# A change to a kernel

A Trainium2 kernel in Tile. Each change is traced through the code before it is run; then its result is given, and at the end why.

## The inputs

From the reference program:

~~~python
D_MODEL = 1024
BATCH = 1
SEQ = 128
DEPTH = 4
DEC_BATCH = 1
DEC_SEQ = 512
PAST_LEN = 128
GRID_W = 64
N_MIXERS = 4
N_FNET = (DEPTH + 3) // 4
N_ATTN = (DEPTH + 2) // 4
N_POOL = (DEPTH + 1) // 4
N_GMLP = DEPTH // 4
N_GROUPS = 4
GROUP_W = D_MODEL // N_GROUPS
HEAD_DIM = 128
N_Q_HEADS = D_MODEL // HEAD_DIM
N_KV_HEADS = 2
Q_PER_KV = N_Q_HEADS // N_KV_HEADS
Q_W = N_Q_HEADS * HEAD_DIM
KV_W = N_KV_HEADS * HEAD_DIM
QKV_W = Q_W + 2 * KV_W
Q_BLOCK = 128
ROPE_THETA = 10000.0
POOL_HALF = (1, 2, 4, 8)
CHUNK = 128
GMLP_W = 2 * D_MODEL
GMLP_GROUPS = 4
GMLP_GW = GMLP_W // GMLP_GROUPS
D_FF = ((8 * D_MODEL // 3 + 127) // 128) * 128
ALPHA = (2 * DEPTH) ** 0.25
BETA = (8 * DEPTH) ** -0.25
LN_EPS = 1e-6
kernel_name = "hybrid_diffusion_prefix_trunk_step"
F32 = jnp.float32
~~~

The reference program's inputs, by name, type and shape:

~~~text
x_prompt: float32 [1, 128, 1024]
x_sample: float32 [1, 512, 1024]
cache_k: float32 [1, 1, 128, 2, 128]
cache_v: float32 [1, 1, 128, 2, 128]
c: float32 [1, 1024]
c_ctx: float32 [1024]
w_mod: float32 [4, 1024, 6144]
b_mod: float32 [4, 6144]
ln_g: float32 [4, 2, 1024]
ln_b: float32 [4, 2, 1024]
ffn_w_up: float32 [4, 1024, 5632]
ffn_conv_w: float32 [4, 3, 2816]
ffn_conv_b: float32 [4, 2816]
ffn_w_down: float32 [4, 2816, 1024]
fnet_w_o: float32 [1, 1024, 1024]
attn_w_qkv: float32 [1, 1024, 1536]
attn_q_norm: float32 [1, 128]
attn_k_norm: float32 [1, 128]
attn_w_o: float32 [1, 1024, 1024]
pool_w: float32 [1, 4, 256, 256]
pool_scale: float32 [1, 1024]
gmlp_w_in: float32 [1, 1024, 4096]
gmlp_b_in: float32 [1, 4096]
gmlp_ln_g: float32 [1, 2048]
gmlp_ln_b: float32 [1, 2048]
gmlp_w_s: float32 [1, 4, 128, 128]
gmlp_b_s: float32 [1, 4, 128]
gmlp_w_o: float32 [1, 2048, 1024]
~~~

## The kernel

This version passes the check below.

~~~python
import math
from contextlib import ExitStack
import numpy as np
import concourse.bass as bass
import concourse.tile as tile
from concourse import mybir
F32 = mybir.dt.float32
F32R = mybir.dt.float32r
AF = mybir.ActivationFunctionType
ALU = mybir.AluOpType
AX = mybir.AxisListType
D = 1024
NK = 8
TS = 512
TP = 128
T = TS + TP
DEPTH = 4
DFF = 2816
NJ = DFF // 128
ALPHA = (2 * DEPTH) ** 0.25
EPS = 1e-6
EPS_POST = EPS / (ALPHA * ALPHA)
NQ = 8
NKV = 2
POOL_HALF = (1, 2, 4, 8)
NGRP = 4
GMW = 2 * D
HALVES = ((0, 256), (256, 640))
HW = 384
SEGS = (((0, 256, 0),), ((256, 512, 0), (512, 640, 1)))
FFN_CHUNKS = ((0, 7), (7, 14), (14, 22))
SKEW = 5
KEEP = 5
HSKEW = 8
VSKEW = 2
BAND_RANGE = ((0, 136), (120, 264), (248, 392), (376, 512), (512, 640))
BAND_KIND = (0, 1, 1, 2, 3)
LNT = 5
BG = 1.0
V_LNG = 0
V_LNB = V_LNG + DEPTH * 2 * NK
V_BMOD = V_LNB + DEPTH * 2 * NK
V_CW = V_BMOD + DEPTH * 48
V_CB = V_CW + DEPTH * 3 * NJ
V_PS = V_CB + DEPTH * NJ
V_BU = V_PS + NK
V_QG = V_BU + 16
V_KG = V_QG + 1
V_C = V_KG + 1
V_CC = V_C + NK
V_N = V_CC + NK
class Kern:
    def __init__(self, ctx, tc, a, upto=None, dbg=None):
        self.tc, self.nc, self.a = tc, tc.nc, a
        self.upto, self.dbg = upto, dbg
        self.n = 0
        P = lambda name, bufs, **kw: ctx.enter_context(tc.tile_pool(name=name, bufs=bufs, **kw))
        self.cp = P("cp", 1)
        self.actp = P("actp", 16)
        self.hlp = P("hlp", 6)
        self.rawp = P("rawp", 4)
        self.tmpp = P("tmpp", 7)
        self.smp = P("smp", 2)
        PS = bass.MemoryType.PSUM
        self.mmp = P("mmp", 4, space=PS)
        self.bcp = P("bcp", 3, space=PS)
        self.stp = P("stp", 1, space=PS)
    def nm(self, s):
        self.n += 1
        return f"{s}{self.n}"
    def act(self, shape=(128, 2, T), dt=F32R):
        return self.actp.tile(list(shape), dt, tag="act", name=self.nm("act"))
    def tmp(self, shape, dt=F32):
        return self.tmpp.tile(list(shape), dt, tag="tmp", name=self.nm("tmp"))
    def raw(self, shape):
        return self.rawp.tile(list(shape), F32, tag="raw", name=self.nm("raw"))
    def small(self, tag, shape, bufs=2):
        return self.smp.tile(list(shape), F32, tag=tag, name=self.nm(tag), bufs=bufs)
    def mm(self, shape=(128, 512)):
        return self.mmp.tile(list(shape), F32, tag="mm", name=self.nm("mm"))
    def bc(self, shape=(128, 512)):
        return self.bcp.tile(list(shape), F32, tag="bc", name=self.nm("bc"))
    def st(self, shape):
        return self.stp.tile(list(shape), F32, tag="st", name=self.nm("st"))
    def load(self, dst, src):
        self.nc.sync.dma_start(dst, src)
    def unit(self, src, shape, e=None):
        nc = self.nc
        r = self.raw(shape)
        self.load(r, src)
        hl = self.hlp.tile([128, 2] + list(shape[1:]), F32R, tag="hl", name=self.nm("hl"))
        nc.scalar.copy(hl[:, 0], r)
        (e or nc.vector).tensor_sub(hl[:, 1], r, hl[:, 0])
        return hl
    def split(self, dst, src):
        self.nc.scalar.copy(dst[:, 0], src)
        self.nc.vector.tensor_sub(dst[:, 1], src, dst[:, 0])
    def mm3(self, out, lhs, rhs, start, stop):
        t = self.nc.tensor
        t.matmul(out, lhs[0], rhs[0], start=start, stop=False)
        t.matmul(out, lhs[0], rhs[1], start=False, stop=False)
        t.matmul(out, lhs[1], rhs[0], start=False, stop=stop)
    def vec(self, col, n=1):
        return self.vecs[:, col:col + n]
    def consts(self):
        nc, a = self.nc, self.a
        cp = self.cp
        self.vecs = cp.tile([128, V_N], F32, name="vecs")
        self.load(self.vecs, a["vecs"])
        idt = self.raw([128, 128])
        self.load(idt, a["ident"])
        self.identr = cp.tile([128, 128], F32R, name="identr")
        nc.scalar.copy(self.identr, idt)
        self.ident = self.identr[:, :].bitcast(F32)
        self.onesD = cp.tile([128, 1], F32, name="onesD")
        nc.vector.memset(self.onesD, 1.0 / D)
        self.ones1 = cp.tile([128, 1], F32, name="ones1")
        nc.vector.memset(self.ones1, 1.0)
        self.onesH = cp.tile([128, 1], F32, name="onesH")
        nc.vector.memset(self.onesH, 1.0 / 128)
        self.mhalf = cp.tile([128, 8], F32, name="mhalf")
        nc.vector.memset(self.mhalf, -0.5)
        self.x = cp.tile([128, NK, T], F32, name="x")
        self.cond = cp.tile([128, NK, 2], F32, name="cond")
        nc.scalar.activation(self.cond[:, :, 0], self.vec(V_C, NK), AF.Silu)
        nc.scalar.activation(self.cond[:, :, 1], self.vec(V_CC, NK), AF.Silu)
        self.condr = cp.tile([128, NK, 4], F32R, name="condr")
        nc.scalar.copy(self.condr[:, :, 0:2], self.cond)
        nc.vector.tensor_sub(self.condr[:, :, 2:4], self.cond, self.condr[:, :, 0:2])
        self.sel = cp.tile([4, 2], F32, name="sel")
        nc.vector.tensor_add(self.sel, self.ident[0:4, 0:2], self.ident[0:4, 2:4])
        self.cbc = cp.tile([128, 2, D], F32, name="cbc")
        for g in range(2):
            for i in range(2):
                ps = self.mm()
                for k in range(4):
                    nc.tensor.matmul(ps[:, 128 * k:128 * k + 128], self.cond[:, 4 * i + k, g:g + 1].to_broadcast([128, 128]),
                                     self.ident, start=True, stop=True)
                nc.scalar.copy(self.cbc[:, g, 512 * i:512 * i + 512], ps)
        self.bgq, self.bgf = [], 0.0
        self.mod = [cp.tile([128, 6, NK, 2], F32, name=f"mod{i}") for i in range(DEPTH)]
    def mod_post(self, L, ft, n, ps):
        nc = self.nc
        ch, kt = divmod(ft, NK)
        dst = self.mod[L][:, ch, kt:kt + n, :]
        nc.vector.tensor_tensor(out=dst, in0=ps, in1=self.vec(V_BMOD + 48 * L + ft, n).unsqueeze(2)
                                .to_broadcast([128, n, 2]), op=ALU.add)
        if ch in (1, 4):
            nc.vector.tensor_scalar(out=dst, in0=dst, scalar1=1.0, scalar2=None, op0=ALU.add)
        elif ch in (2, 5):
            nc.vector.tensor_scalar(out=dst, in0=dst, scalar1=1.0 / ALPHA, scalar2=None, op0=ALU.mult)
    def mod_mv(self, fb):
        nc = self.nc
        us = [self.unit(self.a["wmod0"][fb, i], [128, 2, 512]) for i in range(4)]
        ps = self.mm([4, 512])
        for k in range(NK):
            for p in range(2):
                nc.tensor.matmul(ps, self.condr[:, k, :], us[k // 2][:, p, k % 2], start=(k == 0 and p == 0),
                                 stop=(k == NK - 1 and p == 1))
        sb = self.tmp([4, 512])
        nc.scalar.copy(sb, ps)
        pt = self.st([128, 4, 2])
        for i in range(4):
            nc.tensor.matmul(pt[:, i, :], sb[:, 128 * i:128 * i + 128], self.sel, start=True, stop=True)
        self.mod_post(0, 4 * fb, 4, pt)
    def mod_dve(self, L, f0, f1):
        nc = self.nc
        acc = self.small("macc", [128, f1 - f0, 2, 2], bufs=1)
        for f in range(f0, f1):
            r = self.raw([128, D])
            self.load(r, self.a["wmod"][L - 1, f])
            for i in range(2):
                sl = slice(512 * i, 512 * i + 512)
                for g in range(2):
                    nc.vector.scalar_tensor_tensor(out=self.bc(), in0=r[:, sl], scalar=1.0, in1=self.cbc[:, g, sl],
                                                   op0=ALU.mult, op1=ALU.mult, accum_out=acc[:, f - f0, g, i:i + 1])
                yield
        nc.vector.tensor_add(acc[:, :, :, 0], acc[:, :, :, 0], acc[:, :, :, 1])
        for f in range(f0, f1, NK):
            self.mod_post(L, f, NK, acc[:, f - f0:f - f0 + NK, :, 0])
    def bg(self, n):
        self.bgf += n
        n = int(self.bgf)
        self.bgf -= n
        while n > 0 and self.bgq:
            try:
                next(self.bgq[0])
                n -= 1
            except StopIteration:
                self.bgq.pop(0)
    def bg_all(self):
        while self.bgq:
            self.bg(100)
    def m(self, L, ch, kt, g):
        return self.mod[L][:, ch, kt, g:g + 1]
    def sums_new(self, half):
        w = HALVES[half][1] - HALVES[half][0]
        if w <= 256:
            t = self.tmp([128, 2, w])
            return t[:, 0], t[:, 1], []
        return self.tmp([128, w]), self.tmp([128, w]), []
    def sums_add(self, S, z, t=None, scale=None, bias=None, pool=True):
        nc = self.nc
        s1, s2, seen = S
        src, kw = (z, {}) if t is None else (t, dict(scale=scale, bias=bias))
        if not seen:
            nc.scalar.activation(s2, src, AF.Square, **kw)
            seen.extend([z, None, pool])
            return
        sq = self.small("lnt", [128, z.shape[1]], LNT)
        nc.scalar.activation(sq, src, AF.Square, **kw)
        nc.gpsimd.tensor_add(s1, z, seen[0] if seen[0] is not None else s1)
        self.sums_end(S)
        seen[0], seen[1] = None, sq
    def sums_end(self, S):
        if S[2][1] is not None:
            (self.nc.gpsimd if S[2][2] else self.nc.vector).tensor_add(S[1], S[1], S[2][1])
            S[2][1] = None
    def ln_stats(self, S, half, eps):
        nc, v = self.nc, self.nc.vector
        a, b = HALVES[half]
        nt = (b - a) // 128
        S[2][2] = False
        self.sums_end(S)
        st = self.st([128, 2, 3])
        for q in range(2):
            for t in range(nt):
                nc.tensor.matmul(st[:, q, t:t + 1], S[q][:, 128 * t:128 * t + 128], self.onesD, start=True, stop=True)
        cv = self.small("lnv", [128, 2, 3])
        w = self.small("lnw", [128, 3])
        n = slice(0, nt)
        v.tensor_copy(cv[:, 0, n], st[:, 0, n])
        nc.scalar.activation(w[:, n], st[:, 0, n], AF.Square)
        v.tensor_sub(w[:, n], st[:, 1, n], w[:, n])
        v.tensor_scalar(out=w[:, n], in0=w[:, n], scalar1=0.0, scalar2=eps, op0=ALU.max, op1=ALU.add)
        nc.gpsimd.tensor_tensor(out=cv[:, 1, n], in0=w[:, n], in1=self.mhalf[:, n], op=ALU.pow)
        out = []
        for i in range(2):
            ps = self.bc()
            for t in range(nt):
                nc.tensor.matmul(ps[:, 128 * t:128 * t + 128], cv[:, i, t:t + 1].to_broadcast([128, 128]), self.ident,
                                 start=True, stop=True)
            out.append(ps[:, 0:b - a])
        return out
    def ln1(self, MU, R, L, which, half, k, S=None):
        nc = self.nc
        a, b = HALVES[half]
        z = self.x[:, k, a:b]
        scale = self.vec(V_LNG + 16 * L + 8 * which + k)
        bias = self.vec(V_LNB + 16 * L + 8 * which + k)
        t = self.small("lnt", [128, b - a], LNT)
        nc.vector.tensor_sub(t, z, MU)
        nc.vector.tensor_mul(t, t, R)
        nc.scalar.activation(z, t, AF.Identity, scale=scale, bias=bias)
        if S is not None:
            self.sums_add(S, z, t, scale, bias, pool=False)
    def ln2(self, MU, R, L, ch, half, k, box):
        nc = self.nc
        a, b = HALVES[half]
        t = self.small("lnt", [128, b - a], LNT)
        nc.vector.tensor_sub(t, self.x[:, k, a:b], MU)
        nc.vector.tensor_mul(t, t, R)
        hf = box.get("hf")
        if hf is not None:
            dst = hf[k // 2][:, k % 2, a:b]
        elif half == 0:
            dst = box["h32"][:, k, :]
        else:
            dst = t
        for s0, s1, g in SEGS[half]:
            sl = slice(s0 - a, s1 - a)
            nc.scalar.activation(dst[:, sl], t[:, sl], AF.Identity, scale=self.m(L, ch + 1, k, g), bias=self.m(L, ch, k, g))
        if half == 1 and hf is None:
            h = box["h"][k]
            nc.scalar.copy(h[:, 0, a:b], t)
            (nc.gpsimd if k % 2 else nc.vector).tensor_sub(h[:, 1, a:b], t, h[:, 0, a:b])
    def late(self, box):
        a, b = HALVES[0]
        for k in range(NK):
            self.split(box["h"][k][:, :, a:b], box["h32"][:, k, :])
    def evac(self, ps, L, ch, m, half, gate=None):
        nc = self.nc
        a, _ = HALVES[half]
        for s0, s1, g in SEGS[half]:
            sc = self.m(L, ch, m, g) if gate is None else gate[:, m, g:g + 1]
            nc.vector.scalar_tensor_tensor(out=self.x[:, m, s0:s1], in0=ps[:, s0 - a:s1 - a], scalar=sc,
                                           in1=self.x[:, m, s0:s1], op0=ALU.mult, op1=ALU.add)
    def project(self, gs, units, L, ch, after):
        ws = {}
        for half in range(2):
            S = self.sums_new(half)
            a, b = HALVES[half]
            for m in (range(NK) if half == 0 else range(NK - 1, -1, -1)):
                if half == 0 or m < NK - KEEP:
                    ws[m] = units(m)
                ps = self.mm([128, b - a])
                n = len(gs)
                for i in range(n):
                    self.mm3(ps, ws[m](i), (gs[i][:, 0, a:b], gs[i][:, 1, a:b]), i == 0, i == n - 1)
                self.evac(ps, L, ch, m, half)
                self.sums_add(S, self.x[:, m, a:b])
            after(half, S)
    def new_h(self):
        return [self.act() for _ in range(NK)]
    def up_mm(self, hs, w, half):
        a, b = HALVES[half]
        ps = self.mm([128, b - a])
        for k in range(NK):
            self.mm3(ps, (w[:, 0, k], w[:, 1, k]), (hs[k][:, 0, a:b], hs[k][:, 1, a:b]), k == 0, k == NK - 1)
        return ps
    def up_mm32(self, h32, w):
        a, b = HALVES[0]
        ps = self.mm([128, b - a])
        for k in range(NK):
            self.nc.tensor.matmul(ps, w[:, k, :], h32[:, k, :], start=k == 0, stop=k == NK - 1)
        return ps
    def raw_unit(self, src, shape=(128, NK, 128)):
        r = self.raw(shape)
        self.load(r, src)
        return r
    def ffn_a(self, ap, ps, half):
        nc = self.nc
        if half == 0:
            nc.scalar.copy(ap[:, 1:257], ps)
        else:
            nc.scalar.copy(ap[:, 257:513], ps[:, 0:256])
            nc.scalar.copy(ap[:, 514:642], ps[:, 256:384])
    def ffn_g(self, L, j, ap, bA, bB):
        nc = self.nc
        cw = lambda i: self.vec(V_CW + (3 * L + i) * NJ + j)
        c = self.tmp([128, 641])
        nc.scalar.activation(c, ap[:, 0:641], AF.Identity, scale=cw(0), bias=self.vec(V_CB + L * NJ + j))
        for i in (1, 2):
            nc.vector.scalar_tensor_tensor(out=c, in0=ap[:, i:i + 641], scalar=cw(i), in1=c, op0=ALU.mult, op1=ALU.add)
        nc.scalar.activation(c, c, AF.Gelu_apprx_tanh)
        g = self.tmp([128, T])
        nc.vector.tensor_mul(g[:, 0:256], c[:, 0:256], bA)
        nc.vector.tensor_mul(g[:, 256:512], c[:, 256:512], bB[:, 0:256])
        nc.vector.tensor_mul(g[:, 512:640], c[:, 513:641], bB[:, 256:384])
        o = self.act()
        self.split(o, g)
        return o
    def pads(self, ap):
        for c in (0, 513, 642):
            self.nc.gpsimd.memset(ap[:, c:c + 1], 0.0)
    def ffn(self, L, box, side, after):
        nc, a = self.nc, self.a
        hs, h32 = box["h"], box["h32"]
        gs = {}
        def wu(i):
            return self.unit(a["wup"][L, i], [128, NK, 128])
        def skew():
            held = []
            for j in range(SKEW):
                t = self.act([128, T + 3 + 256], F32)
                self.pads(t)
                self.ffn_a(t, self.up_mm32(h32, self.raw_unit(a["wup"][L, 2 * j])), 0)
                nc.scalar.copy(t[:, T + 3:T + 259], self.up_mm32(h32, self.raw_unit(a["wup"][L, 2 * j + 1])))
                held.append(t)
            self.late(box)
            for j in range(SKEW):
                t = held[j]
                wa, wb = wu(2 * j), wu(2 * j + 1)
                self.ffn_a(t, self.up_mm(hs, wa, 1), 1)
                bB = self.up_mm(hs, wb, 1)
                gs[j] = self.ffn_g(L, j, t, t[:, T + 3:T + 259], bB)
        def up(j):
            wa, wb = wu(2 * j), wu(2 * j + 1)
            ap = self.tmp([128, T + 3])
            self.pads(ap)
            self.ffn_a(ap, self.up_mm(hs, wa, 0), 0)
            self.bg(BG)
            self.ffn_a(ap, self.up_mm(hs, wa, 1), 1)
            self.bg(BG)
            bA = self.up_mm(hs, wb, 0)
            self.bg(BG)
            bB = self.up_mm(hs, wb, 1)
            self.bg(BG)
            gs[j] = self.ffn_g(L, j, ap, bA, bB)
        def down_unit(k0, k1):
            def f(m):
                w = self.unit(a["wdn"][L, m, :, k0:k1, :], [128, k1 - k0, 128])
                return lambda i: (w[:, 0, i], w[:, 1, i])
            return f
        def down(k0, k1, last):
            us = down_unit(k0, k1)
            g = [gs[j] for j in range(k0, k1)]
            if last:
                self.project(g, us, L, 5, after)
                return
            for m in range(NK):
                w = us(m)
                for half in range(2):
                    x0, x1 = HALVES[half]
                    ps = self.mm([128, x1 - x0])
                    for i in range(k1 - k0):
                        self.mm3(ps, w(i), (g[i][:, 0, x0:x1], g[i][:, 1, x0:x1]), i == 0, i == k1 - k0 - 1)
                    self.evac(ps, L, 5, m, half)
                    self.bg(BG)
        pend = None
        for ci, (k0, k1) in enumerate(FFN_CHUNKS):
            if ci == 0:
                skew()
            for j in range(max(k0, SKEW), k1):
                up(j)
                side(j)
                if pend is not None and j == k0:
                    down(*pend, False)
                    pend = None
            pend = (k0, k1)
        self.bg_all()
        down(*pend, True)
    def boundary(self, L, which, box):
        def after(half, S):
            MU, R = self.ln_stats(S, half, EPS_POST)
            if L == DEPTH - 1 and which == 1:
                a, b = HALVES[half]
                for k in range(NK):
                    self.ln1(MU, R, L, which, half, k)
                    self.load(self.a["y"][:, k, a:b], self.x[:, k, a:b])
                return
            nL, ch = (L, 3) if which == 0 else (L + 1, 0)
            if half == 0:
                if which == 1 and nL == 2:
                    box["hf"] = [self.act([128, 2, T], F32) for _ in range(NK // 2)]
                else:
                    box["h"] = self.new_h()
                    box["h32"] = self.hlp.tile([128, NK, 256], F32, tag="hl", name=self.nm("h32"))
            S = self.sums_new(half)
            for k in range(NK):
                self.ln1(MU, R, L, which, half, k, S)
            MU, R = self.ln_stats(S, half, EPS)
            for k in range(NK):
                self.ln2(MU, R, nL, ch, half, k, box)
        return after
    def fnet(self, after):
        nc, a = self.nc, self.a
        xn = [[self.act([128, 5, 256]) for _ in range(2)] for _ in range(NGRP)]
        for t in range(5):
            xt = self.raw([128, D])
            self.load(xt, a["xtok"][:, t, :])
            bs = self.small("bs", [128, 2, 6])
            nc.vector.bn_stats(bs[:, 0, :], xt[:, 0:512])
            nc.vector.bn_stats(bs[:, 1, :], xt[:, 512:1024])
            mv = self.small("mv", [128, 2])
            nc.vector.bn_aggr(mv, bs)
            r = self.small("r0", [128, 2])
            nc.vector.tensor_scalar(out=r[:, 0:1], in0=mv[:, 1:2], scalar1=EPS, scalar2=None, op0=ALU.add)
            nc.gpsimd.tensor_tensor(out=r[:, 1:2], in0=r[:, 0:1], in1=self.mhalf[:, 0:1], op=ALU.pow)
            nc.vector.tensor_scalar(out=xt, in0=xt, scalar1=mv[:, 0:1], scalar2=r[:, 1:2],
                                    op0=ALU.subtract, op1=ALU.mult)
            for g in range(NGRP):
                nc.scalar.copy(xn[g][0][:, t, :], xt[:, 256 * g:256 * g + 256])
                nc.vector.tensor_sub(xn[g][1][:, t, :], xt[:, 256 * g:256 * g + 256], xn[g][0][:, t, :])
        F = [self.unit(a["dft_t"][:, 2 * i:2 * i + 2, :], [128, 2, 512]) for i in range(2)]
        Fp = self.unit(a["dft_p"], [128, 128])
        for fb in (2, 0, 3, 1):
            self.mod_mv(fb)
        CS = self.unit(a["dft_c"], [128, 2, 2, 256])
        self.load(self.x, a["xT"])
        o = []
        for g in range(NGRP):
            A = []
            for kt in range(2):
                k = 2 * g + kt
                sl = slice(128 * kt, 128 * kt + 128)
                ps = self.mm()
                for t in range(4):
                    self.mm3(ps, (xn[g][0][:, t, sl], xn[g][1][:, t, sl]),
                             (F[t // 2][:, 0, t % 2], F[t // 2][:, 1, t % 2]), t == 0, t == 3)
                pp = self.bc([128, 128])
                self.mm3(pp, (xn[g][0][:, 4, sl], xn[g][1][:, 4, sl]), (Fp[:, 0], Fp[:, 1]), True, True)
                at = self.tmp([128, T])
                sc = [self.m(0, 1, k, i) for i in range(2)]
                nc.scalar.activation(at[:, 0:257], ps[:, 0:257], AF.Identity, scale=sc[0])
                nc.scalar.activation(at[:, 257:322], pp[:, 0:65], AF.Identity, scale=sc[1])
                nc.scalar.activation(at[:, 322:577], ps[:, 257:512], AF.Identity, scale=sc[0])
                nc.scalar.activation(at[:, 577:640], pp[:, 65:128], AF.Identity, scale=sc[1])
                for c, gr, n in ((0, 0, TS), (257, 1, TP)):
                    nc.vector.scalar_tensor_tensor(out=at[:, c:c + 1], in0=self.m(0, 0, k, gr), scalar=math.sqrt(n),
                                                   in1=at[:, c:c + 1], op0=ALU.mult, op1=ALU.add)
                hl = self.act()
                self.split(hl, at)
                A.append(hl)
            for lt in range(2):
                ls = slice(128 * lt, 128 * lt + 128)
                out = self.tmp([128, T])
                P, Q = self.mm(), self.mm()
                for kt in range(2):
                    self.mm3(P[:, 0:322], (CS[:, 0, 0, kt, ls], CS[:, 1, 0, kt, ls]),
                             (A[kt][:, 0, 0:322], A[kt][:, 1, 0:322]), kt == 0, kt == 1)
                for kt in range(2):
                    self.mm3(Q[:, 0:318], (CS[:, 0, 1, kt, ls], CS[:, 1, 1, kt, ls]),
                             (A[kt][:, 0, 322:640], A[kt][:, 1, 322:640]), kt == 0, kt == 1)
                qs = self.small("lnt", [128, 318], LNT)
                nc.scalar.copy(qs, Q[:, 0:318])
                for base, n, p0, q0 in ((0, TS, 0, 0), (512, TP, 257, 255)):
                    h = n // 2
                    p1, q = P[:, p0 + 1:p0 + h], qs[:, q0:q0 + h - 1]
                    nc.scalar.copy(out[:, base:base + 1], P[:, p0:p0 + 1])
                    nc.scalar.copy(out[:, base + h:base + h + 1], P[:, p0 + h:p0 + h + 1])
                    nc.vector.tensor_sub(out[:, base + 1:base + h], p1, q)
                    nc.vector.tensor_add(out[:, base + h + 1:base + n][:, ::-1], p1, q)
                hl = self.act()
                self.split(hl, out)
                o.append(hl)
        for fb in range(4, 10):
            self.mod_mv(fb)
        def us(m):
            w = self.unit(a["wfo"][m], [128, NK, 128])
            return lambda i: (w[:, 0, i], w[:, 1, i])
        self.project(o, us, 0, 2, after)
    def attention(self, box, after):
        nc, a = self.nc, self.a
        hs, h32 = box["h"], box["h32"]
        kq = [self.act([128, 2, T], F32) for _ in range((NKV + NQ) // 2)]
        msq = self.smp.tile([128, NKV + NQ, 5], F32, tag="msq", name="msq", bufs=1)
        inv = self.smp.tile([128, NKV + NQ, 5], F32, tag="rq", name="rq", bufs=1)
        wi = lambda i: a["wqk"][NQ + i if i < NKV else i - NKV]
        dst = lambda i: kq[i // 2][:, i % 2, :]
        def head(i, half, ps):
            x0, x1 = HALVES[half]
            sq = self.tmp([128, HW])[:, 0:x1 - x0]
            nc.scalar.activation(sq, ps, AF.Square)
            nc.scalar.activation(dst(i)[:, x0:x1], ps, AF.Identity, scale=self.vec(V_KG if i < NKV else V_QG))
            n = (x1 - x0) // 128
            st = self.mm([128, 3])
            for t in range(n):
                nc.tensor.matmul(st[:, t:t + 1], sq[:, 128 * t:128 * t + 128], self.onesH, start=True, stop=True)
            nc.vector.tensor_scalar(out=msq[:, i, x0 // 128:x1 // 128], in0=st[:, 0:n], scalar1=EPS, scalar2=None,
                                    op0=ALU.add)
        def rope(x):
            t = self.tmp([128, TS])
            for p in (0, 32, 64, 96):
                q = p ^ 32
                self.load(t[p:p + 32, :], x[q:q + 32, 0:TS])
            nc.vector.tensor_mul(t, t, sin)
            nc.gpsimd.tensor_mul(x[:, 0:TS], x[:, 0:TS], cos)
            nc.vector.tensor_add(x[:, 0:TS], x[:, 0:TS], t)
        for i in range(HSKEW):
            head(i, 0, self.up_mm32(h32, self.raw_unit(wi(i))))
        self.late(box)
        for i in range(HSKEW):
            head(i, 1, self.up_mm(hs, self.unit(wi(i), [128, NK, 128]), 1))
        cos = self.tmp([128, TS])
        self.load(cos, a["cos"])
        sin = self.tmp([128, TS])
        self.load(sin, a["sin"])
        cr = self.raw([128, 2, 256])
        self.load(cr, a["cache"])
        K = []
        kp = self.small("kp", [128, 2, 128], 1)
        for kv in range(NKV):
            kr = dst(kv)
            r = inv[:, kv, :]
            nc.gpsimd.tensor_tensor(out=r, in0=msq[:, kv, :], in1=self.mhalf[:, 0:5], op=ALU.pow)
            R = [self.mm(), self.mm([128, 128])]
            for t in range(5):
                nc.tensor.matmul(R[t // 4][:, 128 * (t % 4):128 * (t % 4) + 128],
                                 r[:, t:t + 1].to_broadcast([128, 128]), self.ident, start=True, stop=True)
            nc.vector.tensor_mul(kr[:, 0:TS], kr[:, 0:TS], R[0])
            nc.vector.tensor_mul(kp[:, kv], kr[:, TS:T], R[1])
            self.load(a["new_k"][kv], kp[:, kv])
            rope(kr)
            hl = self.act()
            self.split(hl[:, :, 0:TS], kr[:, 0:TS])
            self.split(hl[:, :, TS:T], cr[:, 0, 128 * kv:128 * kv + 128])
            K.append(hl)
        V = [self.act([128, 5, 256]) for _ in range(2)]
        vp = self.small("vp", [128, 256], 1)
        wv = [self.unit(a["wv"][:, 4 * i:4 * i + 4, :], [128, 4, 256]) for i in range(2)]
        for t in range(5):
            ps = self.mm([128, 256])
            for k in range(NK):
                sl = slice(128 * t, 128 * t + 128)
                self.mm3(ps, (hs[k][:, 0, sl], hs[k][:, 1, sl]), (wv[k // 4][:, 0, k % 4], wv[k // 4][:, 1, k % 4]),
                         k == 0, k == NK - 1)
            if t < 4:
                nc.scalar.copy(V[0][:, t, :], ps)
                nc.vector.tensor_sub(V[1][:, t, :], ps, V[0][:, t, :])
            else:
                nc.scalar.copy(vp, ps)
                self.load(a["new_v"], vp)
        nc.scalar.copy(V[0][:, 4, :], cr[:, 1])
        nc.vector.tensor_sub(V[1][:, 4, :], cr[:, 1], V[0][:, 4, :])
        for i in range(NKV, NKV + NQ):
            if i >= HSKEW:
                w = self.unit(wi(i), [128, NK, 128])
                for half in range(2):
                    head(i, half, self.up_mm(hs, w, half))
            nc.gpsimd.tensor_tensor(out=inv[:, i, :], in0=msq[:, i, :], in1=self.mhalf[:, 0:5], op=ALU.pow)
            nc.vector.tensor_scalar(out=inv[:, i, :], in0=inv[:, i, :], scalar1=1.0 / math.sqrt(128.0), scalar2=None,
                                    op0=ALU.mult)
            rope(dst(i))
        def softmax(parts, c, p):
            n = len(parts)
            mx = self.small("mx", [128, 4], 4)
            sm = self.small("sm", [128, 4], 4)
            for i, s in enumerate(parts):
                nc.vector.reduce_max(mx[:, i:i + 1], s, axis=AX.X)
            if n > 1:
                nc.vector.tensor_max(mx[:, 0:1], mx[:, 0:1], mx[:, 1:2])
            nc.vector.tensor_scalar(out=mx[:, 3:4], in0=mx[:, 0:1], scalar1=c, scalar2=-1.0, op0=ALU.mult, op1=ALU.mult)
            o = 0
            for i, s in enumerate(parts):
                w = s.shape[1]
                nc.scalar.activation(p[:, o:o + w], s, AF.Exp, bias=mx[:, 3:4], scale=c, accum_out=sm[:, i:i + 1])
                o += w
            if n > 1:
                nc.vector.tensor_add(sm[:, 0:1], sm[:, 0:1], sm[:, 1:2])
            nc.vector.reciprocal(sm[:, 3:4], sm[:, 0:1])
            dg = self.small("dg", [128, 128])
            nc.vector.tensor_scalar(out=dg, in0=self.ident, scalar1=sm[:, 3:4], scalar2=None, op0=ALU.mult)
            return dg
        o = []
        for h in range(NQ):
            kv = h // (NQ // NKV)
            ks = slice(128 * kv, 128 * kv + 128)
            qh = dst(NKV + h)
            oh = self.act()
            self.split(oh[:, :, 0:TS], qh[:, 0:TS])
            sp = self.mm([128, 128])
            nc.tensor.matmul(sp, qh[:, TS:T], kp[:, kv], start=True, stop=True)
            p = self.tmp([128, T])
            dg = softmax([sp], inv[:, NKV + h, 4:5], p)
            T1 = self.bc([128, 128])
            nc.tensor.matmul(T1, p[:, 0:128], dg, start=True, stop=True)
            nc.scalar.copy(p[:, 128:256], T1)
            po = self.bc([128, 128])
            nc.tensor.matmul(po, vp[:, ks], p[:, 128:256], start=True, stop=True)
            nc.scalar.copy(oh[:, 0, TS:T], po)
            nc.vector.tensor_sub(oh[:, 1, TS:T], po, oh[:, 0, TS:T])
            for qp in range(2):
                pt = [self.act([128, 5, 256]) for _ in range(2)]
                for ti in range(2):
                    t = 2 * qp + ti
                    sl = slice(128 * t, 128 * t + 128)
                    s = [self.mm([128, 320]) for _ in range(2)]
                    for i in range(2):
                        self.mm3(s[i], (oh[:, 0, sl], oh[:, 1, sl]),
                                 (K[kv][:, 0, 320 * i:320 * i + 320], K[kv][:, 1, 320 * i:320 * i + 320]), True, True)
                    p = self.tmp([128, T])
                    dg = softmax(s, inv[:, NKV + h, t:t + 1], p)
                    qs = slice(128 * ti, 128 * ti + 128)
                    for k0, k1 in ((0, 4), (4, 5)):
                        Tp = self.bc([128, k1 - k0, 128])
                        for kt in range(k0, k1):
                            nc.tensor.matmul(Tp[:, kt - k0, :], p[:, 128 * kt:128 * kt + 128], dg, start=True, stop=True)
                        nc.scalar.copy(pt[0][:, k0:k1, qs], Tp)
                        nc.vector.tensor_sub(pt[1][:, k0:k1, qs], Tp, pt[0][:, k0:k1, qs])
                po = self.bc([128, 256])
                for kt in range(5):
                    self.mm3(po, (V[0][:, kt, ks], V[1][:, kt, ks]), (pt[0][:, kt, :], pt[1][:, kt, :]), kt == 0, kt == 4)
                os = slice(256 * qp, 256 * qp + 256)
                nc.scalar.copy(oh[:, 0, os], po)
                nc.vector.tensor_sub(oh[:, 1, os], po, oh[:, 0, os])
            o.append(oh)
        def us(m):
            w = self.unit(a["wao"][m], [128, NK, 128])
            return lambda i: (w[:, 0, i], w[:, 1, i])
        self.project(o, us, 1, 2, after)
    def pool(self, box, after):
        nc, a = self.nc, self.a
        hf = box["hf"]
        gate = self.smp.tile([128, NK, 2], F32, tag="pgate", name="pgate", bufs=1)
        nc.vector.tensor_tensor(out=gate, in0=self.mod[2][:, 2, :, :],
                                in1=self.vec(V_PS, NK).unsqueeze(2).to_broadcast([128, NK, 2]), op=ALU.mult)
        w = [self.raw_unit(a["wpool"][i], [128, 2, 2, 256]) for i in range(2)]
        u = [self.act([128, D], F32) for _ in range(5)]
        for ts in ((0, 1), (2, 3, 4)):
            for i in range(2):
                for t in ts:
                    ps = self.mm()
                    for gi in range(2):
                        for kt in range(2):
                            nc.tensor.matmul(ps[:, 256 * gi:256 * gi + 256], hf[2 * i + gi][:, kt, 128 * t:128 * t + 128],
                                             w[i][:, gi, kt, :], start=(gi == 0 and kt == 0), stop=(gi == 1 and kt == 1))
                    nc.scalar.copy(u[t][:, 512 * i:512 * i + 512], ps)
        zero = self.tmp([1, 512], F32R)
        nc.vector.tensor_scalar(out=zero, in0=self.cbc[0:1, 0, 0:512], scalar1=0.0, scalar2=None, op0=ALU.mult)
        band = [self.act([128, 2, 4, 144], F32) for _ in range(2)]
        for i in range(2):
            self.load(band[i], a["band"][i])
        for half in range(2):
            x0, x1 = HALVES[half]
            S = self.sums_new(half)
            for m in range(NK):
                ps = self.mm([128, x1 - x0])
                nc.tensor.matmul(ps, zero[:, 0:128], zero[:, 0:x1 - x0], start=True, stop=False)
                for t in range(5):
                    lo, hi = BAND_RANGE[t]
                    c0, c1 = max(lo, x0), min(hi, x1)
                    if c0 >= c1:
                        continue
                    off = 128 * t - 8
                    nc.tensor.matmul(ps[:, c0 - x0:c1 - x0], u[t][:, 128 * m:128 * m + 128],
                                     band[m // 4][:, (m // 2) % 2, BAND_KIND[t], c0 - off:c1 - off], start=False,
                                     stop=(t == 4 or BAND_RANGE[t + 1][0] >= x1))
                self.evac(ps, 2, 2, m, half, gate)
                self.sums_add(S, self.x[:, m, x0:x1])
            after(half, S)
    def gmlp(self, box, after):
        nc, a = self.nc, self.a
        hs, h32 = box["h"], box["h32"]
        v0 = [self.tmp([128, 5, 128]) for _ in range(2)]
        v = [None] + [self.act([128, 5, 256], F32) for _ in range(7)]
        def vt(f, t):
            return v0[f][:, t, :] if f < 2 else v[f // 2][:, t, 128 * (f % 2):128 * (f % 2) + 128]
        stats = self.tmp([128, 5, 9, 6])
        def v_post(fb, t, ps, bias):
            z = self.tmp([128, 512])
            nc.vector.tensor_add(z, ps, bias)
            for f, i, n in (((0, 0, 1), (1, 1, 1), (2, 2, 2)) if fb == 0 else ((4 * fb, 0, 2), (4 * fb + 2, 2, 2))):
                d = vt(f, t) if n == 1 else v[f // 2][:, t, :]
                nc.scalar.activation(d, z[:, 128 * i:128 * i + 128 * n], AF.Gelu_apprx_tanh)
                nc.vector.bn_stats(stats[:, t, (f + 2) // 2 if f > 1 else f, :], d)
        def v_bias(fb):
            bias = self.tmp([128, 512])
            self.load(bias, a["gbc"][:, 0, fb])
            return bias
        for fb in range(VSKEW):
            ps = [self.mm(), self.mm()]
            for i in range(4):
                w = self.raw_unit(a["wgv"][fb, i], [128, 2, 512])
                for k in (2 * i, 2 * i + 1):
                    for t in range(2):
                        nc.tensor.matmul(ps[t], h32[:, k, 128 * t:128 * t + 128], w[:, k % 2], start=k == 0, stop=k == NK - 1)
            bias = v_bias(fb)
            for t in range(2):
                v_post(fb, t, ps[t], bias)
        self.late(box)
        for fb in range(4):
            w = [self.unit(a["wgv"][fb, i], [128, 2, 512]) for i in range(4)]
            bias = v_bias(fb)
            for t in range(2 if fb < VSKEW else 0, 5):
                sl = slice(128 * t, 128 * t + 128)
                ps = self.mm()
                for k in range(NK):
                    self.mm3(ps, (hs[k][:, 0, sl], hs[k][:, 1, sl]), (w[k // 2][:, 0, k % 2], w[k // 2][:, 1, k % 2]),
                             k == 0, k == NK - 1)
                v_post(fb, t, ps, bias)
        mv = self.smp.tile([128, 5, 2], F32, tag="vmv", name="vmv", bufs=1)
        rv = self.smp.tile([128, 5], F32, tag="vrv", name="vrv", bufs=1)
        for t in range(5):
            nc.vector.bn_aggr(mv[:, t, :], stats[:, t])
        nc.vector.tensor_scalar(out=rv, in0=mv[:, :, 1], scalar1=EPS, scalar2=None, op0=ALU.add)
        rv2 = self.smp.tile([128, 5], F32, tag="vrv2", name="vrv2", bufs=1)
        nc.gpsimd.tensor_tensor(out=rv2, in0=rv, in1=self.mhalf[:, 0:5], op=ALU.pow)
        wsT = self.tmp([128, 4, 128])
        self.load(wsT, a["wsT"])
        bsb = self.tmp([128, 4, 128])
        self.load(bsb, a["bsb"])
        gs = []
        def chain(k0, k1, last):
            g = gs[k0:k1]
            def us2():
                box = {}
                def us(m):
                    if m % 2 == 0 or m // 2 not in box:
                        box[m // 2] = self.unit(a["wgo"][m // 2, :, :, k0:k1, :], [128, 2, k1 - k0, 128])
                    w = box[m // 2]
                    return lambda i: (w[:, 0, m % 2, i], w[:, 1, m % 2, i])
                return us
            us = us2()
            if last:
                self.project(g, us, 3, 2, after)
                return
            for m in range(NK):
                w = us(m)
                for half in range(2):
                    x0, x1 = HALVES[half]
                    ps = self.mm([128, x1 - x0])
                    for i in range(k1 - k0):
                        self.mm3(ps, w(i), (g[i][:, 0, x0:x1], g[i][:, 1, x0:x1]), i == 0, i == k1 - k0 - 1)
                    self.evac(ps, 3, 2, m, half)
        bounds = {1: (0, 1), 2: (1, 2), 4: (2, 4), 8: (4, 8), 12: (8, 12), 16: (12, 16)}
        for f in range(16):
            gr = f // 4
            if f % 2 == 0:
                if f % 4 == 0:
                    lg, lb = self.tmp([128, 512]), self.tmp([128, 512])
                    self.load(lg, a["gbc"][:, 1, gr])
                    self.load(lb, a["gbc"][:, 2, gr])
                cs = slice(256 * ((f // 2) % 2), 256 * ((f // 2) % 2) + 256)
                for t in range(5):
                    if f == 0:
                        parts = [(vt(i, t), slice(128 * i, 128 * i + 128)) for i in range(2)]
                    else:
                        parts = [(v[f // 2][:, t, :], cs)]
                    for x, c in parts:
                        nc.vector.scalar_tensor_tensor(out=x, in0=x, scalar=mv[:, t, 0:1], in1=lg[:, c],
                                                       op0=ALU.subtract, op1=ALU.mult)
                        nc.vector.scalar_tensor_tensor(out=x, in0=x, scalar=rv2[:, t:t + 1], in1=lb[:, c],
                                                       op0=ALU.mult, op1=ALU.add)
            wu = self.unit(a["wgu"][f], [128, NK, 128])
            u = self.tmp([128, T])
            for half in range(2):
                x0, x1 = HALVES[half]
                ps = self.up_mm(hs, wu, half)
                nc.scalar.activation(u[:, x0:x1], ps, AF.Gelu_apprx_tanh, bias=self.vec(V_BU + f))
            s1, s2 = self.mm([128, 4, 128]), self.mm([128, 1, 128])
            for t in range(5):
                dst = s1[:, t, :] if t < 4 else s2[:, 0, :]
                nc.tensor.matmul(dst, vt(f, t), wsT[:, gr, :], start=True, stop=True)
            g32 = self.tmp([128, 5, 128])
            nc.vector.tensor_tensor(out=g32[:, 0:4, :], in0=s1, in1=bsb[:, gr:gr + 1, :].to_broadcast([128, 4, 128]),
                                    op=ALU.add)
            nc.vector.tensor_tensor(out=g32[:, 4:5, :], in0=s2, in1=bsb[:, gr:gr + 1, :], op=ALU.add)
            gf = g32.rearrange("p a b -> p (a b)")
            nc.vector.tensor_mul(gf, gf, u)
            hl = self.act()
            self.split(hl, gf)
            gs.append(hl)
            if f + 1 in bounds:
                chain(*bounds[f + 1], f == 15)
    def dump(self):
        for k in range(NK):
            self.load(self.a["y"][:, k, :], self.x[:, k, :])
    def build(self):
        self.consts()
        prev = None
        for L in range(DEPTH):
            box = {}
            after = self.boundary(L, 0, box)
            if L == 0:
                self.fnet(after)
            else:
                [None, self.attention, self.pool, self.gmlp][L](prev, after)
            if self.upto == (L, 0):
                return self.dump()
            prev = {}
            nxt = L + 1
            def side(j, nxt=nxt, L=L):
                if L == 0 and j in (5, 6):
                    self.mod_mv(j + 5)
                if j == 6 and nxt < DEPTH:
                    self.bgq += [self.mod_dve(nxt, 16 * i, 16 * i + 16) for i in range(3)]
            self.ffn(L, box, side, self.boundary(L, 1, prev))
            if self.upto == (L, 1):
                return self.dump()
def _c(a):
    return np.ascontiguousarray(a)
def _fm(a):
    a = a.reshape(a.shape[:-1] + (a.shape[-1] // 128, 128))
    return np.moveaxis(a, -1, 0)
def _tables():
    f32 = np.float32
    t = {}
    def dft_seq(n):
        k = np.arange(n)
        ang = 2 * np.pi * (np.outer(k, k) % n) / n
        c, s = np.cos(ang) / np.sqrt(n), np.sin(ang) / np.sqrt(n)
        return np.concatenate([c[:, :n // 2 + 1], s[:, 1:n // 2]], 1)
    t["dft_t"] = dft_seq(512).reshape(4, 128, 512).transpose(1, 0, 2).astype(f32)
    t["dft_p"] = dft_seq(128).astype(f32)
    k = np.arange(256)
    ang = 2 * np.pi * (np.outer(k, k) % 256) / 256
    cs = np.stack([np.cos(ang), np.sin(ang)]) / 16.0
    t["dft_c"] = cs.reshape(2, 2, 128, 256).transpose(2, 0, 1, 3).astype(f32)
    t["ident"] = np.eye(128, dtype=f32)
    inv = (f32(10000.0) ** (-np.arange(32, dtype=f32) / f32(32))).astype(f32)
    pos = np.arange(512)
    row, col = (pos // 64).astype(f32), (pos % 64).astype(f32)
    cos, sin = np.zeros((128, 512)), np.zeros((128, 512))
    for d in range(128):
        h, r = divmod(d, 64)
        q, i = divmod(r, 32)
        a = ((row if h == 0 else col) * inv[i]).astype(f32).astype(np.float64)
        cos[d] = np.cos(a)
        sin[d] = (-1 if q == 0 else 1) * np.sin(a)
    t["cos"], t["sin"] = cos.astype(f32), sin.astype(f32)
    band = np.zeros((4, 4, 128, 144))
    for g, w in enumerate(POOL_HALF):
        for kind, (o, n) in enumerate(((0, 512), (128, 512), (384, 512), (0, 128))):
            for q in range(max(o - 8, 0), min(o + 136, n)):
                lo, hi = max(q - w, 0), min(q + w, n)
                for p in range(max(lo, o), min(hi, o + 128)):
                    band[g, kind, p - o, q - o + 8] = 1.0 / (hi - lo)
                if o <= q < o + 128:
                    band[g, kind, q - o, q - o + 8] -= 1.0
    t["band"] = band.reshape(2, 2, 4, 128, 144).transpose(0, 3, 1, 2, 4).astype(f32)
    return t
def _layout(i):
    f = {}
    x = np.concatenate([i["x_sample"][0], i["x_prompt"][0]], 0)
    f["xtok"] = x.reshape(5, 128, D).transpose(1, 0, 2)
    f["xT"] = x.T.reshape(NK, 128, T).transpose(1, 0, 2)
    cols = [_fm(i["ln_g"]).reshape(128, -1), _fm(i["ln_b"]).reshape(128, -1), _fm(i["b_mod"]).reshape(128, -1),
            _fm(i["ffn_conv_w"]).reshape(128, -1), _fm(i["ffn_conv_b"]).reshape(128, -1),
            _fm(i["pool_scale"][0]), _fm(i["gmlp_b_in"][0, :GMW]),
            i["attn_q_norm"][0][:, None], i["attn_k_norm"][0][:, None], _fm(i["c"][0]), _fm(i["c_ctx"])]
    f["vecs"] = np.concatenate(cols, 1)
    f["wmod0"] = i["w_mod"][0].reshape(4, 2, 128, 12, 512).transpose(3, 0, 2, 1, 4)
    f["wmod"] = i["w_mod"][1:].reshape(DEPTH - 1, D, 48, 128).transpose(0, 2, 3, 1)
    def wtiles(w):
        kk, mm = w.shape
        return w.reshape(kk // 128, 128, mm // 128, 128).transpose(2, 1, 0, 3)
    up = np.stack([wtiles(w) for w in i["ffn_w_up"]])
    f["wup"] = np.stack([up[:, :NJ], up[:, NJ:]], 2).reshape(DEPTH, 2 * NJ, 128, NK, 128)
    f["wdn"] = np.stack([wtiles(w) for w in i["ffn_w_down"]])
    f["wfo"] = wtiles(i["fnet_w_o"][0])
    f["wqk"] = wtiles(i["attn_w_qkv"][0][:, :1280])
    f["wv"] = i["attn_w_qkv"][0][:, 1280:].reshape(NK, 128, 256).transpose(1, 0, 2)
    f["wao"] = wtiles(i["attn_w_o"][0])
    ck = i["cache_k"][0, 0].transpose(2, 1, 0).reshape(128, 256)
    cv = i["cache_v"][0, 0].reshape(128, 256)
    f["cache"] = np.stack([ck, cv], 1)
    f["wpool"] = i["pool_w"][0].reshape(2, 2, 2, 128, 256).transpose(0, 3, 1, 2, 4)
    gw = i["gmlp_w_in"][0]
    f["wgu"] = wtiles(gw[:, :GMW])
    f["wgv"] = gw[:, GMW:].reshape(4, 2, 128, 4, 512).transpose(3, 0, 2, 1, 4)
    gb = np.stack([i["gmlp_b_in"][0, GMW:], i["gmlp_ln_g"][0], i["gmlp_ln_b"][0]]).reshape(3, 4, 512)
    f["gbc"] = np.broadcast_to(gb[None], (128, 3, 4, 512))
    f["wsT"] = i["gmlp_w_s"][0].transpose(2, 0, 1)
    f["bsb"] = np.broadcast_to(i["gmlp_b_s"][0][None], (128, 4, 128))
    f["wgo"] = i["gmlp_w_o"][0].reshape(16, 128, 4, 2, 128).transpose(2, 1, 3, 0, 4)
    f.update(_tables())
    return {k: _c(v) for k, v in f.items()}
_OUTS = {"y": (128, NK, T), "new_k": (2, 128, 128), "new_v": (128, 256)}
def kernel(**inputs):
    import concourse.bacc as _bacc
    from concourse.bass_utils import run_bass_kernel_spmd as _run
    ins = _layout({k: np.asarray(v) for k, v in inputs.items()})
    nc = _bacc.Bacc("TRN2", target_bir_lowering=False, num_devices=1)
    aps, arrays = {}, {}
    for n, v in ins.items():
        arrays[f"in_{n}"] = v
        aps[n] = nc.dram_tensor(f"in_{n}", v.shape, F32, kind="ExternalInput").ap()
    for n, s in _OUTS.items():
        aps[n] = nc.dram_tensor(f"out_{n}", s, F32, kind="ExternalOutput").ap()
    with tile.TileContext(nc) as tc, ExitStack() as ctx:
        Kern(ctx, tc, aps).build()
    r = _run(nc, [arrays], core_ids=[0]).results[0]
    y = np.asarray(r["out_y"]).transpose(2, 1, 0).reshape(T, D)
    new_k = np.asarray(r["out_new_k"]).transpose(2, 0, 1).reshape(1, 1, 128, 2, 128)
    new_v = np.asarray(r["out_new_v"]).reshape(1, 1, 128, 2, 128)
    return _c(y[TS:].reshape(1, TP, D)), _c(y[:TS].reshape(1, TS, D)), _c(new_k), _c(new_v)
~~~

## The check

Each version is built for the chip and then run in the instruction-level simulator with its race detector on. The run must end, and the outputs must be finite and agree with the reference within bounds. A version can fail by a data race, a semaphore race, a deadlock, NaN or inf, wrong values, a read of memory that it has not written, or a refusal by the build. The simulator fills memory that was never written with NaN and refuses most reads of bytes that still belong to an earlier tile. Tile gives a tile its slot at its first write; tiles of one tag take their slots in the order in which the code first writes them, while other ready work may be reordered; a deadlock over slots is found when the kernel is built. The race detector takes semaphore waits and drains, with what follows from them, as order. Queue order serves between TensorE's matmuls and transposes, except in the row-tile case below; on another engine it does not order a compute instruction's write after an earlier compute instruction's read, whatever the distance. It also counts as data races, when nothing orders them, two engines on one PSUM bank and 32-partition quadrant, reads included; two matmuls from different row tiles of one tiling mode into one bank and quadrant; and two Pool instructions in which different Q7 cores both read or both write the same 16 partitions, the cores being counted from each operand's start partition. A wait on an engine's compute instruction covers its earlier compute instructions. Most reads of SBUF or PSUM bytes last written under another tensor's name are refused, padding included.

## Change 1, to the kernel above

~~~diff
--- before.py
+++ after.py
@@ -59,7 +59,7 @@
         self.actp = P("actp", 16)
         self.hlp = P("hlp", 6)
         self.rawp = P("rawp", 4)
-        self.tmpp = P("tmpp", 7)
+        self.tmpp = P("tmpp", 5)
         self.smp = P("smp", 2)
         PS = bass.MemoryType.PSUM
         self.mmp = P("mmp", 4, space=PS)
@@ -137,6 +137,7 @@
                     nc.tensor.matmul(ps[:, 128 * k:128 * k + 128], self.cond[:, 4 * i + k, g:g + 1].to_broadcast([128, 128]),
                                      self.ident, start=True, stop=True)
                 nc.scalar.copy(self.cbc[:, g, 512 * i:512 * i + 512], ps)
+        self.aps = [cp.tile([128, T + 3], F32, name=f"ap{i}") for i in range(2)]
         self.bgq, self.bgf = [], 0.0
         self.mod = [cp.tile([128, 6, NK, 2], F32, name=f"mod{i}") for i in range(DEPTH)]
     def mod_post(self, L, ft, n, ps):
@@ -328,46 +329,51 @@
     def ffn_g(self, L, j, ap, bA, bB):
         nc = self.nc
         cw = lambda i: self.vec(V_CW + (3 * L + i) * NJ + j)
-        c = self.tmp([128, 641])
-        nc.scalar.activation(c, ap[:, 0:641], AF.Identity, scale=cw(0), bias=self.vec(V_CB + L * NJ + j))
-        for i in (1, 2):
-            nc.vector.scalar_tensor_tensor(out=c, in0=ap[:, i:i + 641], scalar=cw(i), in1=c, op0=ALU.mult, op1=ALU.add)
+        c = self.tmp([128, T])
+        segs = ((slice(0, 512), 0), (slice(512, 640), 513))
+        for sl, o in segs:
+            n = sl.stop - sl.start
+            nc.scalar.activation(c[:, sl], ap[:, o:o + n], AF.Identity, scale=cw(0), bias=self.vec(V_CB + L * NJ + j))
+            for i in (1, 2):
+                nc.vector.scalar_tensor_tensor(out=c[:, sl], in0=ap[:, o + i:o + i + n], scalar=cw(i), in1=c[:, sl],
+                                               op0=ALU.mult, op1=ALU.add)
         nc.scalar.activation(c, c, AF.Gelu_apprx_tanh)
         g = self.tmp([128, T])
         nc.vector.tensor_mul(g[:, 0:256], c[:, 0:256], bA)
-        nc.vector.tensor_mul(g[:, 256:512], c[:, 256:512], bB[:, 0:256])
-        nc.vector.tensor_mul(g[:, 512:640], c[:, 513:641], bB[:, 256:384])
+        nc.vector.tensor_mul(g[:, 256:640], c[:, 256:640], bB)
         o = self.act()
         self.split(o, g)
         return o
-    def pads(self, ap):
-        for c in (0, 513, 642):
-            self.nc.gpsimd.memset(ap[:, c:c + 1], 0.0)
+    def pads(self):
+        for ap in self.aps:
+            for c in (0, 513, 642):
+                self.nc.gpsimd.memset(ap[:, c:c + 1], 0.0)
     def ffn(self, L, box, side, after):
         nc, a = self.nc, self.a
         hs, h32 = box["h"], box["h32"]
         gs = {}
+        self.pads()
         def wu(i):
             return self.unit(a["wup"][L, i], [128, NK, 128])
         def skew():
             held = []
             for j in range(SKEW):
-                t = self.act([128, T + 3 + 256], F32)
-                self.pads(t)
-                self.ffn_a(t, self.up_mm32(h32, self.raw_unit(a["wup"][L, 2 * j])), 0)
-                nc.scalar.copy(t[:, T + 3:T + 259], self.up_mm32(h32, self.raw_unit(a["wup"][L, 2 * j + 1])))
+                t = self.tmp([128, 2, 256], F32)
+                for q in range(2):
+                    nc.scalar.copy(t[:, q], self.up_mm32(h32, self.raw_unit(a["wup"][L, 2 * j + q])))
                 held.append(t)
             self.late(box)
             for j in range(SKEW):
                 t = held[j]
                 wa, wb = wu(2 * j), wu(2 * j + 1)
-                self.ffn_a(t, self.up_mm(hs, wa, 1), 1)
+                ap = self.aps[j % 2]
+                self.ffn_a(ap, t[:, 0], 0)
+                self.ffn_a(ap, self.up_mm(hs, wa, 1), 1)
                 bB = self.up_mm(hs, wb, 1)
-                gs[j] = self.ffn_g(L, j, t, t[:, T + 3:T + 259], bB)
+                gs[j] = self.ffn_g(L, j, ap, t[:, 1], bB)
         def up(j):
             wa, wb = wu(2 * j), wu(2 * j + 1)
-            ap = self.tmp([128, T + 3])
-            self.pads(ap)
+            ap = self.aps[j % 2]
             self.ffn_a(ap, self.up_mm(hs, wa, 0), 0)
             self.bg(BG)
             self.ffn_a(ap, self.up_mm(hs, wa, 1), 1)
@@ -702,7 +708,7 @@
     def gmlp(self, box, after):
         nc, a = self.nc, self.a
         hs, h32 = box["h"], box["h32"]
-        v0 = [self.tmp([128, 5, 128]) for _ in range(2)]
+        v0 = [t[:, 0:T].rearrange("p (t f) -> p t f", t=5) for t in self.aps]
         v = [None] + [self.act([128, 5, 256], F32) for _ in range(7)]
         def vt(f, t):
             return v0[f][:, t, :] if f < 2 else v[f // 2][:, t, 128 * (f % 2):128 * (f % 2) + 128]
~~~

### Trace

1. The diff in order.
   - `tmpp` goes from 7 slots to 5, all under tag `tmp`.
   - Two persistent `cp` tiles `self.aps` are added, [128, 643] F32 each.
   - `ffn_g`: `c` becomes [128, 640], computed in two segments, and the last two products merge into `g[:, 256:640]`.
   - `pads` takes no argument and clears columns 0, 513 and 642 of both `aps`, once per `ffn`.
   - `skew`: the held tiles move from tag `act` to `self.tmp([128, 2, 256], F32)`, and the second loop stages through `self.aps[j % 2]`.
   - `up`: `ap` becomes `self.aps[j % 2]`.
   - `gmlp`: `v0` becomes views of `aps` instead of two `tmp` tiles.

2. Space. The largest `tmp` tile was 643 F32 = 2572 bytes, and 7 of them are 18004 bytes. The largest is now 640 F32 = 2560 bytes, so 5 take 12800, and `aps` adds 2 x 2572 = 5144, giving 17944. The `act` slot stays at 5120 bytes, set by `(128, 2, T)`. Usage does not grow, so the allocator has no new reason to refuse.

3. Convolution indices. Segment one has `o=0`, `n=512`: the taps read columns 0..511, 1..512 and 2..513. Data sits in 1..512 and the pads are 0 and 513. Segment two has `o=513`, `n=128`: the taps read 513..640, 514..641 and 515..642. Data sits in 514..641 and the pads are 513 and 642. Output columns 512..639 match the old 513..640. `bB` is 384 wide, the same as `g[:, 256:640]`. The arithmetic agrees.

4. Are the pads intact when read? `ffn_a` writes 1:257, 257:513 and 514:642 and never touches 0, 513 or 642. `gmlp` overwrites columns 0..639 through `v0`, but the following `ffn` calls `self.pads()` before its first `ffn_a`. Column 642 is cleared in every `ffn`. Tile derives the order between the GpSimd memset, ScalarE copies and VectorE reads from access history on the same tile. No unwritten column is read.

5. Engines and operands. `self.ffn_a(ap, t[:, 0], 0)` is a ScalarE copy SBUF to SBUF of 256 columns, which is legal. `bA` is now `t[:, 1]`, SBUF, and `bB` is PSUM. The merged VectorE product therefore has one PSUM input, within the Trainium skill's limit of one on the PSUM page. The `v0` view `t[:, 0:T].rearrange("p (t f) -> p t f", t=5)` splits 640 into 5 x 128 with partitions still in dim 0.

6. Slot question: how many `tmp` slots does `skew` hold when `ffn_g` asks for `c`? `SKEW = 5`. The first loop makes one `t = self.tmp([128, 2, 256], F32)` per trip, written by `nc.scalar.copy(t[:, q], ...)`.
   - Trip 0 takes a first slot (call it s0), once earlier sums tiles are released.
   - Trip 2 takes s2.
   - Trip 4 takes s4.

   Nothing in this loop reads the held tiles. `raw_unit` uses tag `raw`, `up_mm32` uses PSUM `mm`, and `self.late(box)` writes `box["h"]` tiles of tag `act`. After trip 4 all five slots are live.

7. Second loop, j = 0. `wu` takes `raw` and `hl`. `self.ffn_a(ap, t[:, 0], 0)` reads held[0] and releases nothing, because `t[:, 1]` is still to be read. `ffn_g` then does `c = self.tmp([128, T])`, the sixth `tmp` tile in write order, whose first write is `nc.scalar.activation(c[:, sl], ...)`. That write needs one of s0..s4.
   - held[0] is last read by `nc.vector.tensor_mul(g[:, 0:256], c[:, 0:256], bA)` with `bA = t[:, 1]`. This instruction reads `c`, so it cannot run before `c` is written. It also writes `g`, a seventh `tmp` tile.
   - held[1] is last read by the same line at j = 1, which reads the `c` of j = 1. Tiles of one tag get first writes in code order, so that `c` comes after the `c` of j = 0.
   - held[4] is likewise behind the fifth `c`.

   Could an older tile free a slot instead? With five slots, all five belong to held tiles once held[4] is written, and held[4] is written before `c` in tag order. Could reordering free one? Every final reader of s0..s4 depends on a `c` not yet placed. The cycle is: `c` waits for the release of a held tile, and that release waits for the product that reads `c`.

8. Comparison with the earlier code. There the held tiles lived in `act` with 16 slots and `c` and `g` found free `tmp` slots among 7. Here 5 held plus `c` and `g` need 7 slots at once against 5, so the edit removes exactly the slack it needs.

9. Earlier stages, to see whether something else is met first. `fnet` holds `at`, then `out`, then at most the sums tiles: one tile for half 0, two for half 1, and new sums in `after`. `mod_mv` uses one `sb`. None reaches five tiles blocked on each other. The first `ffn` at L = 0 is therefore where scheduling gets stuck.

10. Later, `gmlp` at f = 0 holds `wsT`, `bsb`, `lg`, `lb` and `u`, and `g32` is a sixth. `lg` is last read by the f = 2 normalisation, which needs neither `g32` nor a new tile, so hoisting can free it. This place is tight but secondary.

11. Weighing. Indices, pads, operand legality and space close. The slot cycle at `c` in the first `ffn_g` of `skew` holds on every schedule and arises while the kernel is being built, ahead of any simulated value. The forecast is a deadlock over the `tmp` slots.

Verdict before the run: it deadlocks (chance of passing: 2 in 100).

### Result

The version deadlocked.

~~~text
DeadlockException: Deadlock detected!
Tile tmp388_2208 (needed by I-2209, InstActivation from kernel.py::336) is waiting for a slot of tag 'tmp' of pool 'tmpp' (bufs=5); all of that tag's slots are held by tmp357_2004, tmp362_2029, tmp367_2054, tmp372_2079, tmp377_2104.
Tile mm413_2387 (needed by I-2388, InstMatmult from kernel.py::100) is waiting for a slot of tag 'mm' of pool 'mmp' (bufs=4); all of that tag's slots are held by mm387_2183, mm396_2260, mm404_2310, mm405_2337.
Tile hl439_2659 (needed by I-2660, InstTensorCopy from kernel.py::92) is waiting for a slot of tag 'hl' of pool 'hlp' (bufs=6); all of that tag's slots are held by hl410_2378, hl412_2383, hl419_2455, hl421_2460, hl428_2532, hl430_2537.
Tile raw449_2703 (needed by I-2704, InstDMACopy from kernel.py::86) is waiting for a slot of tag 'raw' of pool 'rawp' (bufs=4); all of that tag's slots are held by raw438_2657, raw440_2662, raw442_2667, raw444_2672.
If the tiles on a line above must be live at the same time, raise bufs= for their tag or give some of them another tag.
  line 937, in kernel: with tile.TileContext(nc) as tc, ExitStack() as ctx:
~~~

## Trying a fix

Steps 6 to 8 found this fault: `tmp357` to `tmp377` are the five held tiles, and `tmp388` is the waiting `c`. Holding them under `act` leaves `tmpp` at 5. Step 10's place is mended too: `wsT` moves to `raw`, so `g32` fits as a fifth `tmp` tile.

~~~diff
--- before.py
+++ after.py
@@ -359,5 +359,5 @@
             held = []
             for j in range(SKEW):
-                t = self.tmp([128, 2, 256], F32)
+                t = self.act([128, 2, 256], F32)
                 for q in range(2):
                     nc.scalar.copy(t[:, q], self.up_mm32(h32, self.raw_unit(a["wup"][L, 2 * j + q])))
@@ -753,5 +753,5 @@
         rv2 = self.smp.tile([128, 5], F32, tag="vrv2", name="vrv2", bufs=1)
         nc.gpsimd.tensor_tensor(out=rv2, in0=rv, in1=self.mhalf[:, 0:5], op=ALU.pow)
-        wsT = self.tmp([128, 4, 128])
+        wsT = self.raw([128, 4, 128])
         self.load(wsT, a["wsT"])
         bsb = self.tmp([128, 4, 128])
~~~

In `skew`, `act` again holds 8 `h` tiles plus 5 held ones, 13 of 16, and each held tile frees its slot after its own product, so `c` and `g` need two free `tmp` slots. In `gmlp`, `bsb`, `lg`, `lb`, `u` and `g32` make exactly five. `wsT` takes 2048 bytes of a 4096-byte `raw` slot and leaves three for the units. No pool grows. The remaining risk is a fault in the `aps` views that the deadlock hid. Chance of passing: 90 in 100.

The patched version passed the check.

The run confirms that the two moves together pass with `tmpp` at 5, and the `aps` views pass with them; the patched version was not run on a chip. The patch cures the fault. It gives up the move of the held tiles out of `act`, and one `raw` slot for as long as `wsT` is live. The need for moving `wsT` is not proven.

## Why change 1 failed

The rule that decides is the check's own: a tile gets its slot at its first write, and tiles of one tag are first written in code order. A slot cannot be freed by an instruction that reads a later tile of the same tag still waiting for one. Before the change the held tiles had the 16 `act` slots, and `c` and `g` drew on seven `tmp` slots that no held tile occupied.

On a chip. The build stops while the instructions are being ordered, so no program exists and nothing reaches a chip.

The trace in hindsight. Steps 6 and 7 decided it and hold: they count the held tiles, then ask what each release reads. Step 8 named both earlier protections, the `act` tag and the seven slots; the patched version keeps five slots, and the `act` tag is enough at this place.

Step 10 called the `gmlp` slots "tight but secondary". The failing version never got that far, and the patched version takes `wsT` out of the count, so no run shown settles whether six tiles there would have been placed by hoisting. The pads, the merged product and the `v0` views of steps 3 to 5 stand unchanged in the patched version.

To carry over. When a change moves tiles held across a loop into a smaller or busier tag, count the held tiles plus every tile of that tag first written up to and including the instruction that makes the earliest release, and check whether that instruction itself reads or writes one of the new tiles. Here it reads `c` and writes `g`, so both count.
